# Low halves of the RWKV projection weight tiles computed on the Vector engine instead of GpSimd

A Trainium2 kernel in raw Bass, reviewed for correctness before it was run.

## The reference

~~~python
import math
import jax, jax.numpy as jnp
from jax import lax
import numpy as np
D_MODEL = 1024
BATCH = 1
SEQ = 512
DEPTH = 1
HEAD_DIM = 64
BRANCH_WIDTH = 8 * HEAD_DIM
RWKV_HEADS = BRANCH_WIDTH // HEAD_DIM
RWKV_WIDTH = BRANCH_WIDTH
RWKV_W_LORA = 64
RWKV_A_LORA = 64
RWKV_G_LORA = 128
RWKV_LN_EPS = 64e-5
NSA_HEADS = BRANCH_WIDTH // HEAD_DIM
NSA_KV_GROUPS = 2
NSA_WIDTH = BRANCH_WIDTH
NSA_KV_WIDTH = NSA_KV_GROUPS * HEAD_DIM
CMP_STRIDE = 16
CMP_LEN = 2 * CMP_STRIDE
CMP_HIDDEN = 256
SEL_BLOCK = 64
SEL_TOPK = 16
SEL_OVERLAP_W = (1.0, 2.0, 2.0, 2.0, 1.0)
SEL_FORCE_SCORE = 1e4
NSA_WINDOW = 512
Q_BLOCK = 128
SWA_HEADS = BRANCH_WIDTH // HEAD_DIM
SWA_KV_HEADS = 2
SWA_WIDTH = BRANCH_WIDTH
SWA_KV_WIDTH = SWA_KV_HEADS * HEAD_DIM
SWA_WINDOW = 128
REL_BUCKETS = 32
REL_MAX_DIST = 1024
FFN_HIDDEN = ((8 * D_MODEL + 3 * 256 - 1) // (3 * 256)) * 256
N_BRANCHES = 3
NORM_EPS = 1e-6
NEG_INF = -1e30
RWKV_COLS = 3 * RWKV_WIDTH + RWKV_W_LORA + RWKV_A_LORA + RWKV_G_LORA
NSA_COLS = NSA_WIDTH + 6 * NSA_KV_WIDTH + 3 * NSA_HEADS
SWA_COLS = SWA_WIDTH + 2 * SWA_KV_WIDTH
GATE_COLS = N_BRANCHES * D_MODEL
IN_COLS = RWKV_COLS + NSA_COLS + SWA_COLS + GATE_COLS
kernel_name = "hybrid_rwkv7_nsa_swa_gated_trunk"
def _split(x, sizes):
    idx = [int(v) for v in np.cumsum(sizes)[:-1]]
    return jnp.split(x, idx, axis=-1)
def rms_norm(x, g):
    xf = x.astype(jnp.float32)
    y = xf * lax.rsqrt(jnp.mean(xf * xf, axis=-1, keepdims=True) + NORM_EPS)
    return (y * g.astype(jnp.float32)).astype(x.dtype)
def t5_bucket(dist):
    n = jnp.maximum(dist, 0)
    max_exact = REL_BUCKETS // 2
    nf = jnp.maximum(n, 1).astype(jnp.float32)
    large = max_exact + (jnp.log(nf / max_exact) / math.log(REL_MAX_DIST / max_exact)
                         * (REL_BUCKETS - max_exact)).astype(jnp.int32)
    large = jnp.minimum(large, REL_BUCKETS - 1)
    return jnp.where(n < max_exact, n, large)
def rel_bias_2d(table, dist, groups):
    b = table[t5_bucket(dist)].astype(jnp.float32)
    return b.reshape(dist.shape + (groups, -1)).transpose(2, 3, 0, 1)
def masked_softmax(s, mask, sink=None):
    s = jnp.where(mask, s, NEG_INF)
    m = jnp.max(s, axis=-1, keepdims=True)
    if sink is not None:
        m = jnp.maximum(m, sink)
    p = jnp.where(mask, jnp.exp(s - m), 0.0)
    den = jnp.sum(p, axis=-1, keepdims=True)
    if sink is not None:
        den = den + jnp.exp(sink - m)
    return p / jnp.where(den > 0, den, 1.0)
def rwkv7_time_mix(p, mu, w0, w2, a0, a2, g2, k_k, k_a, r_k, ln_w, ln_b):
    B, T, _ = p.shape
    H, N = RWKV_HEADS, HEAD_DIM
    f32 = jnp.float32
    prev = jnp.pad(p, ((0, 0), (1, 0), (0, 0)))[:, :-1]
    p = p + (prev - p) * mu
    r, k, v, zw, za, zg = _split(p, (RWKV_WIDTH,) * 3 + (RWKV_W_LORA, RWKV_A_LORA, RWKV_G_LORA))
    w = -jax.nn.softplus(-(w0 + jnp.tanh(zw) @ w2).astype(f32)) - 0.5
    decay = jnp.exp(-jnp.exp(w))
    a = jax.nn.sigmoid((a0 + za @ a2).astype(f32))
    g = jax.nn.sigmoid(zg) @ g2
    kk = (k * k_k).astype(f32).reshape(B, T, H, N)
    kk = kk / jnp.maximum(jnp.sqrt(jnp.sum(kk * kk, axis=-1, keepdims=True)), 1e-12)
    k = k.astype(f32) * (1.0 + (a - 1.0) * k_a.astype(f32))
    def heads(z):
        return z.astype(f32).reshape(B, T, H, N)
    r_h, w_h, k_h, v_h, a_h = heads(r), heads(decay), heads(k), heads(v), heads(a)
    xs = tuple(jnp.swapaxes(z, 0, 1) for z in (r_h, w_h, k_h, v_h, -kk, kk * a_h))
    def step(S, inp):
        r_t, w_t, k_t, v_t, a_t, b_t = inp
        sa = jnp.einsum('bhij,bhj->bhi', S, a_t)
        S = S * w_t[:, :, None, :] + sa[..., None] * b_t[:, :, None, :] + v_t[..., None] * k_t[:, :, None, :]
        y = jnp.einsum('bhij,bhj->bhi', S, r_t)
        return S, y
    S0 = jnp.zeros((B, H, N, N), f32)
    _, y = lax.scan(step, S0, xs)
    y = jnp.swapaxes(y, 0, 1)
    mean = jnp.mean(y, axis=-1, keepdims=True)
    var = jnp.mean(jnp.square(y - mean), axis=-1, keepdims=True)
    y = ((y - mean) * lax.rsqrt(var + RWKV_LN_EPS)).reshape(B, T, RWKV_WIDTH)
    y = y * ln_w.astype(f32) + ln_b.astype(f32)
    bonus = jnp.sum(r_h * k_h * r_k.astype(f32), axis=-1, keepdims=True) * v_h
    y = y + bonus.reshape(B, T, RWKV_WIDTH)
    return (y * g.astype(f32)).astype(p.dtype)
def nsa_mix(p, pe_k, pe_v, ck_w1, ck_w2, cv_w1, cv_w2, rel_tbl):
    B, T, _ = p.shape
    G, R, N = NSA_KV_GROUPS, NSA_HEADS // NSA_KV_GROUPS, HEAD_DIM
    f32 = jnp.float32
    q, kc, vc, ks, vs, kw, vw, gl = _split(p, (NSA_WIDTH,) + (NSA_KV_WIDTH,) * 6 + (3 * NSA_HEADS,))
    nq = T // Q_BLOCK
    n_cmp = T // CMP_STRIDE - 1
    n_sel = T // SEL_BLOCK
    topk = min(SEL_TOPK, n_sel)
    sel_per_cmp = SEL_BLOCK // CMP_STRIDE
    def compress(z, pe, w1, w2):
        c = z.reshape(B, T // CMP_STRIDE, CMP_STRIDE, G, N)
        blk = jnp.concatenate([c[:, :-1], c[:, 1:]], axis=2) + pe[None, None, :, None, :]
        blk = blk.transpose(0, 3, 1, 2, 4).reshape(B, G, n_cmp, CMP_LEN * N)
        return jax.nn.gelu(blk @ w1) @ w2
    k_cmp = compress(kc, pe_k, ck_w1, ck_w2)
    v_cmp = compress(vc, pe_v, cv_w1, cv_w2)
    cmp_end = jnp.arange(n_cmp) * CMP_STRIDE + (CMP_LEN - 1)
    k_sel = ks.reshape(B, n_sel, SEL_BLOCK, G, N).transpose(0, 3, 1, 2, 4)
    v_sel = vs.reshape(B, n_sel, SEL_BLOCK, G, N).transpose(0, 3, 1, 2, 4)
    pad = ((0, 0), (NSA_WINDOW, 0), (0, 0), (0, 0))
    k_win = jnp.pad(kw.reshape(B, T, G, N), pad)
    v_win = jnp.pad(vw.reshape(B, T, G, N), pad)
    q_blk = (q * HEAD_DIM ** -0.5).reshape(B, nq, Q_BLOCK, G, R, N).transpose(1, 0, 3, 4, 2, 5)
    gates = jax.nn.sigmoid(gl.astype(f32)).reshape(B, nq, Q_BLOCK, 3, G, R).transpose(1, 0, 3, 4, 5, 2)
    tbl_g = rel_tbl.reshape(REL_BUCKETS, G, R).transpose(1, 0, 2).astype(f32)
    b_idx = jnp.arange(B)[:, None, None, None]
    g_idx = jnp.arange(G)[None, :, None, None]
    sel_ids = jnp.arange(n_sel)
    def one_block(args):
        qb, gb, blk = args
        t = blk * Q_BLOCK + jnp.arange(Q_BLOCK)
        dist_c = t[:, None] - cmp_end[None, :]
        s_c = jnp.einsum('bgrqd,bgcd->bgrqc', qb, k_cmp).astype(f32) + rel_bias_2d(rel_tbl, dist_c, G)
        p_c = masked_softmax(s_c, dist_c >= 0)
        o_c = jnp.einsum('bgrqc,bgcd->bgrqd', p_c.astype(v_cmp.dtype), v_cmp)
        imp = jnp.pad(jnp.sum(p_c, axis=2), ((0, 0), (0, 0), (0, 0), (1, sel_per_cmp)))
        imp = sum(wt * lax.slice_in_dim(imp, o, o + sel_per_cmp * (n_sel - 1) + 1, stride=sel_per_cmp, axis=3)
                  for o, wt in enumerate(SEL_OVERLAP_W))
        cur = (t // SEL_BLOCK)[:, None]
        sid = sel_ids[None, :]
        forced = (sid == 0) | (sid == cur) | (sid == cur - 1)
        score = jnp.where(forced, SEL_FORCE_SCORE, jnp.where(sid <= cur, imp, -1.0))
        _, sel = lax.top_k(score, topk)
        k_g = k_sel[b_idx, g_idx, sel].reshape(B, G, Q_BLOCK, topk * SEL_BLOCK, N)
        v_g = v_sel[b_idx, g_idx, sel].reshape(B, G, Q_BLOCK, topk * SEL_BLOCK, N)
        pos = (sel[..., None] * SEL_BLOCK + jnp.arange(SEL_BLOCK)).reshape(B, G, Q_BLOCK, topk * SEL_BLOCK)
        dist_s = t[None, None, :, None] - pos
        bias_s = jnp.moveaxis(tbl_g[g_idx, t5_bucket(dist_s)], -1, 2)
        s_s = jnp.einsum('bgrqd,bgqmd->bgrqm', qb, k_g).astype(f32) + bias_s
        p_s = masked_softmax(s_s, (dist_s >= 0)[:, :, None])
        o_s = jnp.einsum('bgrqm,bgqmd->bgrqd', p_s.astype(v_g.dtype), v_g)
        start = blk * Q_BLOCK
        k_w = lax.dynamic_slice_in_dim(k_win, start, Q_BLOCK + NSA_WINDOW, axis=1)
        v_w = lax.dynamic_slice_in_dim(v_win, start, Q_BLOCK + NSA_WINDOW, axis=1)
        spos = start - NSA_WINDOW + jnp.arange(Q_BLOCK + NSA_WINDOW)
        dist_w = t[:, None] - spos[None, :]
        mask_w = (dist_w >= 0) & (dist_w < NSA_WINDOW) & (spos[None, :] >= 0)
        s_w = jnp.einsum('bgrqd,bsgd->bgrqs', qb, k_w).astype(f32) + rel_bias_2d(rel_tbl, dist_w, G)
        p_w = masked_softmax(s_w, mask_w)
        o_w = jnp.einsum('bgrqs,bsgd->bgrqd', p_w.astype(v_w.dtype), v_w)
        gb = gb[..., None]
        out = gb[:, 0] * o_c + gb[:, 1] * o_s + gb[:, 2] * o_w
        return out.astype(qb.dtype)
    o = lax.map(one_block, (q_blk, gates, jnp.arange(nq)))
    return o.transpose(1, 0, 4, 2, 3, 5).reshape(B, T, NSA_WIDTH)
def swa_sink_mix(p, sinks, rel_tbl):
    B, T, _ = p.shape
    G, R, N, W = SWA_KV_HEADS, SWA_HEADS // SWA_KV_HEADS, HEAD_DIM, SWA_WINDOW
    f32 = jnp.float32
    q, k, v = _split(p, (SWA_WIDTH, SWA_KV_WIDTH, SWA_KV_WIDTH))
    nb = T // W
    q = (q * HEAD_DIM ** -0.5).reshape(B, nb, W, G, R, N)
    k = k.reshape(B, nb, W, G, N)
    v = v.reshape(B, nb, W, G, N)
    shift = ((0, 0), (1, 0), (0, 0), (0, 0), (0, 0))
    kb = jnp.concatenate([jnp.pad(k, shift)[:, :-1], k], axis=2)
    vb = jnp.concatenate([jnp.pad(v, shift)[:, :-1], v], axis=2)
    i = jnp.arange(W)
    j = jnp.arange(2 * W)
    dist = W + i[:, None] - j[None, :]
    valid_key = (jnp.arange(nb)[:, None] > 0) | (j[None, :] >= W)
    mask = ((dist >= 0) & (dist < W))[None] & valid_key[:, None, :]
    s = jnp.einsum('bnqgrd,bnkgd->bngrqk', q, kb).astype(f32) + rel_bias_2d(rel_tbl, dist, G)[None, None]
    sink = sinks.astype(f32).reshape(G, R)[None, None, :, :, None, None]
    pr = masked_softmax(s, mask[None, :, None, None], sink)
    o = jnp.einsum('bngrqk,bnkgd->bnqgrd', pr.astype(vb.dtype), vb)
    return o.reshape(B, T, SWA_WIDTH)
def setup_inputs(seed: int = 0) -> dict:
    key = jax.random.key(seed)
    ks = jax.random.split(key, 32)
    f32 = jnp.float32
    L, D = DEPTH, D_MODEL
    def nrm(k, shape, scale):
        return jax.random.normal(k, shape, f32) * scale
    def gain(k, shape):
        return 1.0 + nrm(k, shape, 0.1)
    return {
        "x": nrm(ks[0], (BATCH, SEQ, D), 1.0),
        "norm_pre_mix": gain(ks[1], (L, D)),
        "norm_post_mix": gain(ks[2], (L, D)),
        "norm_pre_ffn": gain(ks[3], (L, D)),
        "norm_post_ffn": gain(ks[4], (L, D)),
        "w_in": nrm(ks[5], (L, D, IN_COLS), D ** -0.5),
        "rwkv_mu": jax.random.uniform(ks[6], (L, RWKV_COLS), f32),
        "rwkv_w0": jax.random.uniform(ks[7], (L, RWKV_WIDTH), f32, -6.0, 0.0),
        "rwkv_w2": nrm(ks[8], (L, RWKV_W_LORA, RWKV_WIDTH), 0.5 * RWKV_W_LORA ** -0.5),
        "rwkv_a0": nrm(ks[9], (L, RWKV_WIDTH), 0.5),
        "rwkv_a2": nrm(ks[10], (L, RWKV_A_LORA, RWKV_WIDTH), RWKV_A_LORA ** -0.5),
        "rwkv_g2": nrm(ks[11], (L, RWKV_G_LORA, RWKV_WIDTH), RWKV_G_LORA ** -0.5),
        "rwkv_k_k": 0.85 + nrm(ks[12], (L, RWKV_WIDTH), 0.1),
        "rwkv_k_a": 1.0 + nrm(ks[13], (L, RWKV_WIDTH), 0.1),
        "rwkv_r_k": nrm(ks[14], (L, RWKV_HEADS, HEAD_DIM), 0.1),
        "rwkv_ln_w": gain(ks[15], (L, RWKV_WIDTH)),
        "rwkv_ln_b": nrm(ks[16], (L, RWKV_WIDTH), 0.02),
        "nsa_pe_k": nrm(ks[17], (L, CMP_LEN, HEAD_DIM), 0.1),
        "nsa_pe_v": nrm(ks[18], (L, CMP_LEN, HEAD_DIM), 0.1),
        "nsa_ck_w1": nrm(ks[19], (L, CMP_LEN * HEAD_DIM, CMP_HIDDEN), (CMP_LEN * HEAD_DIM) ** -0.5),
        "nsa_ck_w2": nrm(ks[20], (L, CMP_HIDDEN, HEAD_DIM), CMP_HIDDEN ** -0.5),
        "nsa_cv_w1": nrm(ks[21], (L, CMP_LEN * HEAD_DIM, CMP_HIDDEN), (CMP_LEN * HEAD_DIM) ** -0.5),
        "nsa_cv_w2": nrm(ks[22], (L, CMP_HIDDEN, HEAD_DIM), CMP_HIDDEN ** -0.5),
        "swa_sinks": nrm(ks[23], (L, SWA_HEADS), 1.0),
        "rel_bias": nrm(ks[24], (REL_BUCKETS, NSA_HEADS + SWA_HEADS), 0.5),
        "w_branch": nrm(ks[25], (L, N_BRANCHES, BRANCH_WIDTH, D), BRANCH_WIDTH ** -0.5),
        "w_out": nrm(ks[26], (L, D, D), D ** -0.5),
        "ffn_w_gate": nrm(ks[27], (L, D, FFN_HIDDEN), D ** -0.5),
        "ffn_w_up": nrm(ks[28], (L, D, FFN_HIDDEN), D ** -0.5),
        "ffn_w_down": nrm(ks[29], (L, FFN_HIDDEN, D), FFN_HIDDEN ** -0.5),
    }
def reference(x, norm_pre_mix, norm_post_mix, norm_pre_ffn, norm_post_ffn, w_in, rwkv_mu, rwkv_w0, rwkv_w2,
              rwkv_a0, rwkv_a2, rwkv_g2, rwkv_k_k, rwkv_k_a, rwkv_r_k, rwkv_ln_w, rwkv_ln_b, nsa_pe_k, nsa_pe_v,
              nsa_ck_w1, nsa_ck_w2, nsa_cv_w1, nsa_cv_w2, swa_sinks, rel_bias, w_branch, w_out,
              ffn_w_gate, ffn_w_up, ffn_w_down):
    B, T, D = x.shape
    rel_nsa = rel_bias[:, :NSA_HEADS]
    rel_swa = rel_bias[:, NSA_HEADS:]
    for l in range(DEPTH):
        h = rms_norm(x, norm_pre_mix[l])
        proj = h @ w_in[l]
        p_rwkv, p_nsa, p_swa, p_gate = _split(proj, (RWKV_COLS, NSA_COLS, SWA_COLS, GATE_COLS))
        o_rwkv = rwkv7_time_mix(p_rwkv, rwkv_mu[l], rwkv_w0[l], rwkv_w2[l], rwkv_a0[l], rwkv_a2[l],
                                rwkv_g2[l], rwkv_k_k[l], rwkv_k_a[l], rwkv_r_k[l], rwkv_ln_w[l], rwkv_ln_b[l])
        o_nsa = nsa_mix(p_nsa, nsa_pe_k[l], nsa_pe_v[l], nsa_ck_w1[l], nsa_ck_w2[l], nsa_cv_w1[l],
                        nsa_cv_w2[l], rel_nsa)
        o_swa = swa_sink_mix(p_swa, swa_sinks[l], rel_swa)
        gates = jax.nn.sigmoid(p_gate.astype(jnp.float32)).reshape(B, T, N_BRANCHES, D).astype(x.dtype)
        merged = (gates[:, :, 0] * (o_rwkv @ w_branch[l, 0])
                  + gates[:, :, 1] * (o_nsa @ w_branch[l, 1])
                  + gates[:, :, 2] * (o_swa @ w_branch[l, 2]))
        x = x + rms_norm(merged @ w_out[l], norm_post_mix[l])
        h = rms_norm(x, norm_pre_ffn[l])
        f = (jax.nn.silu(h @ ffn_w_gate[l]) * (h @ ffn_w_up[l])) @ ffn_w_down[l]
        x = x + rms_norm(f, norm_post_ffn[l])
    return x
_drawn_inputs = setup_inputs
def setup_inputs(seed=0):
    import zlib
    import numpy as np
    out = dict(_drawn_inputs(seed))
    spreads = {}
    factors = {'rwkv_w2': 3.267, 'rwkv_ln_b': 4.282, 'nsa_pe_k': 8.0, 'swa_sinks': 3.431}
    for name, (base, spread) in spreads.items():
        noise = np.random.default_rng([zlib.crc32(name.encode()), seed]).standard_normal(out[name].shape)
        drawn = base * np.exp(spread * noise) if base else spread * noise
        out[name] = __import__('jax').numpy.asarray(drawn.astype(out[name].dtype))
    for name, factor in factors.items():
        out[name] = (out[name] * factor).astype(out[name].dtype)
    return out
~~~

## The kernel before

This version passed the check below.

Parts that the change does not touch are left out, as marked.

~~~python
import numpy as np
import concourse.bass as bass
from concourse import mybir
F32 = mybir.dt.float32
F32R = mybir.dt.float32r
ALU = mybir.AluOpType
ACT = mybir.ActivationFunctionType
AX = mybir.AxisListType
T, D, P = 512, 1024, 128
HD, NH = 64, 8
BW = NH * HD
KC = D // P
RW_COLS, NSA_COLS, SWA_COLS = 3 * BW + 256, BW + 6 * 128 + 3 * NH, BW + 256
NSA0, SWA0 = RW_COLS, RW_COLS + NSA_COLS
GATE0 = SWA0 + SWA_COLS
FFN = 2816
NF = FFN // P
NCMP = T // 16 - 1
WIN = 128
C = 64
CH = 256
NEG = -1e30
EPS, LN_EPS = 1e-6, 64e-5
BUCKET0 = list(range(16)) + [16, 21, 27, 35, 46, 59, 77, 99, 128, 166, 216, 280, 363, 470]
PAR = {}
# ... lines 26 to 33 left out
CON = {}
# ... lines 35 to 39 left out
NCON, NCONP = _col, 384
# ... lines 41 to 66 left out
JOBS = []
for _n in range(14):
    JOBS.append(("rwkv", _n, 0, 8))
NS0 = len(JOBS)
for _n in range(11):
    JOBS.append(("nsa", _n, 0, 8))
# ... lines 73 to 75 left out
GS = 3
NGA = 1
# ... lines 78 to 83 left out
NGG = 3
# ... lines 85 to 99 left out
ND = NF
for _n in range(ND):
    JOBS.append(("down", _n, 0, 8))
NJ = len(JOBS)
NRAW, NSPL = 4, 2
POOL_HI = [n for n in range(NS0, MERGE0) if not CMP0 <= n < CMP1 + NGG]
SPILLED = [n for n in range(SW0, GC0) if JOBS[n][0] != "cmp"]
NSTAGE = 2
LOADS = [2 if (j[0] in ("nsa", "swa") and j[1] < 4) or (j[0] == "branch" and j[1] % 3) else 1 for j in JOBS]
HOME = {OUT0 + 2: NSPL, OUT0 + 3: NSPL + 1, OUT0 + 4: NSPL + 2, OUT0 + 5: NSPL + 3, FF0: NSPL, FF0 + 1: NSPL + 1,
        DN0 + 18: NSPL + 4, DN0 + 19: NSPL + 5}
FREE = {OUT0 + 2: OUT0, OUT0 + 3: OUT0, OUT0 + 4: OUT0, OUT0 + 5: OUT0, OUT0 + 6: OUT0 + 1, OUT0 + 7: OUT0 + 2,
# ... lines 112 to 123 left out
def loaded_value(n):
    return 16 * sum(LOADS[m] for m in range(n % NRAW, n + 1, NRAW))
FILL = []
PT_UP = len(FILL); FILL += [3, 3, 3, 3, 8]
PT_CP = []
for _cp in range(4):
    PT_CP.append(len(FILL)); FILL += [5 if _cp == 0 else 2, 4, 4] + [0] * 4 + [1, 1, 1, 1, 1, 4]
_left = 8 * (CMP0 - NS0) - sum(FILL)
assert _left >= 0, _left
PT_GN = len(FILL); FILL += [3, _left - 3, 16, 16, 8, 8 * (NGG - 1)]
STEPS = []
# ... lines 135 to 137 left out
NSA_STEPS = len(STEPS)
for _i in range(4):
    STEPS += [("swa", _i, _j, 2) for _j in range(4)]
NST = len(STEPS)
PT_ATT = len(FILL); FILL += [2] * NSA_STEPS + [1] * (NST - NSA_STEPS) + [0] * 3
_ends = np.cumsum([j[3] for j in JOBS[NS0:MERGE0]])
PT_SPLIT = len(FILL); FILL += [_ends[-1] - sum(FILL)]
DONE = []
_k = 0
for _f in FILL:
    _k += _f
    DONE.append(NS0 + int(np.sum(_ends <= _k)))
assert DONE[-1] == MERGE0
FILLED = np.cumsum(FILL)
ATT_JOB = NS0 + int(np.sum(_ends - 8 < FILLED[PT_ATT - 1] + 8))
assert all(j[3] == 8 for j in JOBS[ATT_JOB - 1:MERGE0])
def keys_of(step):
    kind, i, j, b = STEPS[step]
# ... lines 156 to 160 left out
GROUP_END = [max(n for n in range(NST) if group_of_step(n) == o) for o in range(8)]
def build(nc, x, w_in, w_branch, w_out, w_gate, w_up, w_down, w2, a2, g2, ck1, ck2, cv1, cv2, sinks, rel_bias,
# ... lines 163 to 173 left out
    CONP = per.take("CONP", [P, NCONP])
    PARC = per.take("PARC", [P, NPAR1 + NPAR2])
    MISC = per.take("MISC", [P, 96])
    RINV = per.take("RINV", [P, T])
    SQ = per.take("SQ", [P, 2, T])
    SSUM = per.take("SSUM", [P, T])
    WRAW = per.take("WRAW", [P, NRAW, 8, P])
    WHI = per.take("WHI", [P, NSPL, 8, P], F32R)
    WLO = per.take("WLO", [P, NSPL, 8, P], F32R)
    HHI = per.take("HHI", [P, KC, T], F32R)
    HLO = per.take("HLO", [P, KC, T], F32R)
    Z = per.at
    KB = 1024
    def at(name, kb, shape, dt=F32):
        return Region(Z + int(kb * KB)).take(name, shape, dt)
    RW = at("RW", 0, [P, 14, T])
    CUM = at("CUM", 28, [P, 4, T])
    AA = at("AA", 36, [P, 4, T])
    KK = at("KK", 44, [P, 4, T])
    AR = at("AR", 52, [P, 4, 2, P])
    BK = at("BK", 56, [P, 4, 2, P])
    BKT = at("BKT", 60, [P, 2, 4, P])
    SV = at("SV", 64, [P, 2, BW])
    G = at("G", 68, [P, 2, NH, P])
    AL = at("AL", 76, [P, NH, C])
    AM = at("AM", 78, [P, 2, NH, C])
    XS = at("XS", 82, [P, NH, C])
    XC = at("XC", 84, [P, NH, C])
    UI = at("UI", 86, [P, NH, C])
# ... lines 203 to 205 left out
    ST = at("ST", 100, [P, 2, 4, C])
    MASK = at("MASK", 102, [P, NCON - NCONP])
    WA = at("WA", 108.5, [P, BW])
    PSH = at("PSH", 52, [P, 2, T + 1])
    DSH = at("DSH", 57, [P, T])
    TMP = at("TMP", 60, [P, 4, T])
    XTOK0 = at("XTOK0", 76, [P, 4, D])
    PRAW = at("PRAW", 52, [P, 2, P])
    NQ = at("NQ", 110.5, [P, 10, T])
    GL = at("GL", 130.5, [P, T])
    SELT = [at("SELT0", 130.5, [NH, 4, P]), at("SELT1", 58, [NH, 4, P])]
    O = at("O", 0, [P, 3, 4, T])
    VT = at("VT", 24, [P, 3, 4, P])
    SWQ = at("SWQ", 30, [P, 6, T])
    TBS = at("TBS", 42, [P, NH, 256])
    EB = at("EB", 50, [P, 3, 2, T])
    PTB = at("PTB", 62, [P, 2, 2, T])
    TB = at("TB", 74, [P, NH, T])
    GATES = at("GATES", 90, [P, 15, T])
    XHI = at("XHI", 90, [P, 2, 16, 2 * NCMP], F32R)
    XLO = at("XLO", 98, [P, 2, 16, 2 * NCMP], F32R)
    XF = at("XF", 52, [P, 16, 2 * NCMP])
    small = Region(Z + int(118.5 * KB))
    HGT = small.take("HGT", [P, 4, 2 * NCMP])
    KCT = small.take("KCT", [P, NCMP])
    GLT = small.take("GLT", [P, 4, 3 * NH])
    CW2 = small.take("CW2", [P, 2, 2, C])
    ECB = small.take("ECB", [P, 2, 4, 32])
    HG = at("HG", 70, [2 * NCMP, 2, CH])
    HT = at("HT", 72, [2 * NCMP, 2, CH])
    VCZ = at("VCZ", 108.5, [P, 4, 2, C])
    assert small.at <= Z + int(122.5 * KB)
    OHI = at("OHI", 24, [P, 3, 4, T], F32R)
    OLO = at("OLO", 48, [P, 3, 4, T], F32R)
    MHI = at("MHI", 0, [P, KC, T], F32R)
    MLO = at("MLO", 72, [P, KC, T], F32R)
    MT = at("MT", 122, [P, 2, T])
    DSH2 = at("DSH2", 126, [P, 2, T])
    XTOK = at("XTOK", 24, [P, 4, D])
    XWHI = at("XWHI", 40, [P, 4, 8, P], F32R)
    XWLO = at("XWLO", 56, [P, 4, 8, P], F32R)
    GPM = at("GPM", 16, [P, D])
    OX = at("OX", 100, [P, 2, D])
    X1TOK = at("X1TOK", 116, [P, 4, D])
    DHI = at("DHI", 0, [P, NF, T], F32R)
    DLO = at("DLO", 44, [P, NF, T], F32R)
    FT = at("FT", 88, [P, 6, T])
    YWHI = at("YWHI", 88, [P, 2, 8, P], F32R)
    YWLO = at("YWLO", 96, [P, 2, 8, P], F32R)
    GPF = at("GPF", 112, [P, D])
    OTOK = Region(Z - 32 * KB).take("OTOK", [P, 4, D])
    HOT = at("HOT", 24, [33, 1024])
    TBL = at("TBL", 28, [33, 16])
    VR = at("VR", 29, [8, 1024])
    SNK = MISC[:, 0:8]
    EPSC = MISC[:, 8:10]
    PCS = MISC[:, 10:18]
    STAT = MISC[:, 18:42].rearrange("p (a b) -> p a b", b=6)
    CMAX, CWT = MISC[:, 42:50], MISC[:, 50:58]
    NSNK = MISC[:, 72:80]
    FSS, FSTD, FBIAS, FRINV = (MISC[:, a:b] for a, b in ((46, 54), (54, 58), (58, 62), (62, 66)))
    OSS, OSTD, OBIAS, ORINV, XSS, XRINV = (MISC[:, a:b] for a, b in (
        (18, 26), (26, 30), (30, 34), (34, 38), (38, 42), (42, 46)))
    DIAG = SSUM[:, :].rearrange("p (t n) -> p t n", t=4)
# ... lines 270 to 276 left out
    bias_rows = nc.dram_tensor("bias_rows", (8, 1024), F32, kind="Internal").ap()
    spilled = nc.dram_tensor("spilled", (len(SPILLED), P, T), F32, kind="Internal").ap()
# ... lines 279 to 281 left out
    psum = [nc.alloc_psum_tensor(f"ps{n}", [P, T], F32) for n in range(8)]
    DB, R = psum[0:2], psum[2:8]
# ... lines 284 to 288 left out
    def x1_block(h, k):
        return psum[(2, 3, 0, 1, 2, 3, 4, 6)[4 * h + k // 2]][:, 256 * (k % 2):256 * (k % 2) + 256]
    def split_of(n):
        s = slot_of(n)
        if s < NSPL:
# ... lines 294 to 297 left out
    sem = lambda name: nc.alloc_semaphore(name)
    con_in, x_in, par_in, wsmall_in, hot_in = sem("con_in"), sem("x_in"), sem("par_in"), sem("wsmall_in"), sem("hot_in")
    tb_in, tbs_in, g2_in, cw2_in, rows_out = sem("tb_in"), sem("tbs_in"), sem("g2_in"), sem("cw2_in"), sem("rows_out")
    w_loaded = [sem(f"w_loaded{s}") for s in range(NRAW)]
    spill_out = [sem(f"spill_out{e}") for e in range(NSTAGE)]
    swq_in, gates_in = sem("swq_in"), [sem(f"gates_in{s}") for s in range(2)]
    w_hi, w_lo, dense_done, dense_evac = sem("w_hi"), sem("w_lo"), sem("dense_done"), sem("dense_evac")
    prow_T, prow_ok, rel_mm, rel_ok, rel_tbl = sem("prow_T"), sem("prow_ok"), sem("rel_mm"), sem("rel_ok"), sem("rel_tbl")
    rel_in, sc_used = sem("rel_in"), sem("sc_used")
# ... lines 307 to 374 left out
    def raw_of(n):
        slot = WRAW[:, n % NRAW, 0:width_of(n), :]
        wide = {"cmp": CH, "out": T, "down": T}.get(JOBS[n][0])
        return slot.rearrange("p k n -> p (k n)").rearrange("p (k n) -> p k n", n=wide) if wide else slot
    class Chain:
        def __init__(self, eng, name):
            self.eng, self.sem, self.n = eng, nc.alloc_semaphore(name), 0
# ... lines 382 to 390 left out
    with block:
        @block.sync
        def _(sp):
# ... lines 394 to 396 left out
            for n in range(FF0):
                if n < 2:
                    sp.wait_ge((x_in, xtok_in)[n], 16)
                if n - 4 in SPILLED:
                    sp.wait_ge(dense_evac, group_of(n - 4) + 1)
                    sp.dma_start(spilled[SPILLED.index(n - 4)], stage(n - 4)).then_inc(spill_sem(n - 4), 16)
                if n == ATT_JOB + 3:
                    sp.wait_ge(gn_ok, 4)
                    spilled_before(sp, SW0 + 6)
                    sp.dma_start(SWQ[:, :, :], spilled[0:6].rearrange("b p t -> p b t")).then_inc(swq_in, 16)
                for d in range(GS, KC):
                    if n == MERGE0 + max(1, 3 * (d - 2)):
                        sp.wait_ge(pv_mm, NSA_STEPS)
                        if d >= 5:
                            sp.wait_ge(mt_ok, d - 4)
                        spilled_before(sp, GC0)
                        at0, e0 = 3 * d % 15, 6 + 3 * (d - GS)
                        sp.dma_start(GATES[:, at0:at0 + 3, :], spilled[e0:e0 + 3].rearrange("b p t -> p b t"))\
                            .then_inc(gates_in[(d - GS) % 2], 16)
                if n >= NRAW:
                    sp.wait_ge(w_lo, n - NRAW + 1)
                for part, cols, src in job_sources(n):
                    sp.dma_start(raw_of(n)[part, :, cols], src).then_inc(w_loaded[n % NRAW], 16)
            sp.wait_ge(dense_done, OUT0)
            sp.dma_start(XTOK[:, :, :], x.rearrange("(t p) d -> p t d", p=P)).then_inc(xtok_in, 16)
            sp.dma_start(GPM[:, :], bass.AP(par1.tensor, par1.offset + P * PAR["g_post_mix"], [[0, P], [1, D]])).then_inc(gpm_in, 16)
            wg, wu = (w.rearrange("(k p) n -> p k n", p=P) for w in (w_gate, w_up))
            with sp.Fori(0, NF // 2) as i:
                for u in range(4):
                    n = FF0 + u
                    sp.wait_ge(w_lo, i * 4 + (n - NRAW + 1))
                    sp.dma_start(WRAW[:, n % NRAW, :, :],
                                 (wg, wu)[u % 2][:, :, bass.ds(i * (2 * P) + P * (u // 2), P)])\
                        .then_inc(w_loaded[n % NRAW], 16)
            sp.dma_start(GPF[:, :], bass.AP(par1.tensor, par1.offset + P * PAR["g_post_ffn"], [[0, P], [1, D]])).then_inc(gpf_in, 16)
            for n in range(DN0, NJ):
                sp.wait_ge(w_lo, n - NRAW + 1)
                for part, cols, src in job_sources(n):
                    sp.dma_start(raw_of(n)[part, :, cols], src).then_inc(w_loaded[n % NRAW], 16)
            for t in range(4):
                for dh in range(2):
                    sp.wait_ge((fin_pool, fin_dve)[dh], t + 1)
                    cols = slice(T * dh, T * dh + T)
                    sp.dma_start(out.rearrange("(t p) d -> p t d", p=P)[:, t, cols], OTOK[:, t, cols])\
                        .then_inc(out_stored, 16)
            sp.wait_ge(out_stored, 128)
        @block.gpsimd
        def _(pool):
            pool.memset(TBL[:, :], NEG).then_inc(rel_tbl, 1)
            pool.wait_ge(rel_tbl, 1)
            pool.dma_start(TBL[0:32, :], rel_bias).then_inc(rel_in, 16)
            def lo_part(n, chunks):
                hi, lo = split_of(n)
                return pool.tensor_tensor(lo[:, 0:chunks, :], WRAW[:, n % NRAW, 0:chunks, :],
                                          hi[:, 0:chunks, :].bitcast(F32), ALU.subtract)
            def hi_part(n, k0, k1):
                return pool.tensor_copy(WHI[:, n % NSPL, k0:k1, :], WRAW[:, n % NRAW, k0:k1, :])
            def whole_tile(n):
                if n in POOL_HI:
                    pool.wait_ge(w_loaded[n % NRAW], loaded_value(n))
                    pool.wait_ge(dense_done, n - NSPL + 1)
                    hi_part(n, 0, width_of(n)).then_inc(w_hi, 1)
                pool.wait_ge(w_hi, n + 1)
                lo_part(n, width_of(n)).then_inc(w_lo, 1)
            for n in range(ATT_JOB):
                whole_tile(n)
            split = {"at": int(_ends[ATT_JOB - NS0 - 1]), "pieces": 0}
            def split_upto(count):
                while split["at"] < min(count, int(_ends[-1])):
                    n = NS0 + int(np.sum(_ends <= split["at"]))
                    k = 8 - (int(_ends[n - NS0]) - split["at"])
                    if k == 0:
                        pool.wait_ge(w_loaded[n % NRAW], loaded_value(n))
                        pool.wait_ge(dense_done, n - NSPL + 1)
                    hi = hi_part(n, k, k + 2)
                    split["pieces"] += 1
                    if k < 6:
                        hi.then_inc(hi_piece, 1)
                        pool.wait_ge(hi_piece, split["pieces"] - (n - ATT_JOB))
                    else:
                        hi.then_inc(w_hi, 1)
                        pool.wait_ge(w_hi, n + 1)
                    lo = pool.tensor_tensor(WLO[:, n % NSPL, k:k + 2, :], WRAW[:, n % NRAW, k:k + 2, :],
                                            WHI[:, n % NSPL, k:k + 2, :].bitcast(F32), ALU.subtract)
                    if k == 6:
                        lo.then_inc(w_lo, 1)
                    split["at"] += 2
            pool.wait_ge(gn_ok, 4)
            pool.memset(VCZ[:, :, :, :], 0.0).then_inc(zero_ok, 1)
            pool.wait_ge(glt_ok, 1)
            pool.memset(ECB[:, :, :, :], 0.0).then_inc(zero_ok, 1)
            def weigh(n):
                kind, i, j, b = STEPS[n]
                pool.wait_ge(rd_ok, n + 1)
                if kind == "cmp":
                    nc_ = 8 * i + 7
                    e = ECB[:, :, :, :].rearrange("p g j c -> p (g j) c")[:, :, 0:nc_]
                    pool.tensor_tensor(e, e, CWT.unsqueeze(2).broadcast_to([P, NH, nc_]), ALU.mult).then_inc(p_ok, 1)
                    return
                for g in range(2):
                    e, rd = EB[:, n % 3, g, 0:keys_of(n)], STAT[:, n % 4, 4 + g:5 + g]
                    if kind == "nsa":
                        at0 = NH * (1 + b) + j + 4 * g
                        last = pool.tensor_scalar(e, e, rd, GLT[:, i, at0:at0 + 1], ALU.mult, ALU.mult)
                    else:
                        last = pool.tensor_scalar(e, e, rd, None, ALU.mult)
                last.then_inc(p_ok, 1)
            for n in range(NST + 3):
                if n < NST and STEPS[n][0] == "swa":
                    pool.wait_ge(p_T, n - 2)
                    pool.tensor_copy(EB[:, n % 3, :, keys_of(n):keys_of(n) + 1],
                                     NSNK[:, STEPS[n][2]:NH:4].unsqueeze(2)).then_inc(snk_ok, 1)
                if 1 <= n < NST + 1:
                    weigh(n - 1)
                split_upto(int(FILLED[PT_ATT + n]) + 8)
            split_upto(int(_ends[-1]))
            for n in range(MERGE0, FF0):
                whole_tile(n)
            for u in range(4):
                if u == 2:
                    pool.wait_ge(xtok_in, 32)
                    for n in range(8):
                        t, cols = n // 2, slice(T * (n % 2), T * (n % 2) + T)
                        pool.wait_ge(ox_ok, n + 1)
                        pool.tensor_tensor(X1TOK[:, t, cols], OX[:, t % 2, cols], XTOK[:, t, cols], ALU.add).then_inc(x1_ok, 1)
                pool.wait_ge(w_hi, FF0 + u + 1)
                lo_part(FF0 + u, 8).then_inc(w_lo, 1)
            with pool.Fori(0, NF // 2 - 1) as i:
                for u in range(4, 8):
                    pool.wait_ge(w_hi, i * 4 + (FF0 + u + 1))
                    lo_part(FF0 + u, 8).then_inc(w_lo, 1)
            for n in range(DN0, NJ):
                pool.wait_ge(w_hi, n + 1)
                lo_part(n, 8).then_inc(w_lo, 1)
            for t in range(4):
                pool.wait_ge(dn_ox, 2 * t + 1)
                pool.tensor_tensor(OTOK[:, t, 0:T], OTOK[:, t, 0:T], X1TOK[:, t, 0:T], ALU.add).then_inc(fin_pool, 1)
        @block.scalar
        def _(act):
# ... lines 536 to 540 left out
            def hi_part(n):
                act.wait_ge(w_loaded[n % NRAW], loaded_value(n))
                if n >= NSPL:
                    act.wait_ge(dense_done, slot_free(n))
                if n in (CMP0, MERGE0):
                    act.wait_ge(w_hi, n)
                act.activation(split_of(n)[0][:, 0:width_of(n), :], WRAW[:, n % NRAW, 0:width_of(n), :],
                               ACT.Copy).then_inc(w_hi, 1)
            act.wait_ge(prow_ok, 2)
            for k in range(KC):
# ... lines 551 to 567 left out
            act.activation(SQ[:, 0, :], R[4][:, :], ACT.Sqrt, scale=1.0 / D, bias=EPSC[:, 0:1]).then_inc(norm_std, 1)
            for n in range(2, NS0):
                hi_part(n)
                if n == 5:
# ... lines 572 to 661 left out
            act.dma_start(TBS[:, :, :], bass.AP(rows, 640, [[1, P], [1024, NH], [1, 256]])).then_inc(tbs_in, 16)
            act.wait_ge(dense_evac, group_of(NS0 + 10) + 1)
            act.activation(GL[:, :], GL[:, :], ACT.Sigmoid).then_inc(gl_ok, 1)
            act.wait_ge(vtok_T, 1)
# ... lines 666 to 763 left out
            def hi_loop(n, i, chunks):
                act.wait_ge(w_loaded[n % NRAW], i * 16 + loaded_value(n))
                act.wait_ge(dense_done, i * 4 + (n - NSPL + 1))
                act.activation(WHI[:, n % NSPL, 0:chunks, :], WRAW[:, n % NRAW, 0:chunks, :],
                               ACT.Copy).then_inc(w_hi, 1)
            def ffn_act(f, i):
                act.wait_ge(ff_gate, i * 2 + (f + 1))
# ... lines 771 to 812 left out
        def _(dve):
# ... lines 814 to 824 left out
                if kind in ("nsa", "swa") and i < 4:
                    dst = NQ[:, i, :] if kind == "nsa" else stage(n)
                    dve.wait_ge(dense_done, n + 1)
                    ins = dve.scalar_tensor_tensor(out=dst, in0=DB[group_of(n) % 2][:, :], scalar=HD ** -0.5,
                                                   in1=RINV[:, :], op0=ALU.mult, op1=ALU.mult)
                elif kind == "nsa":
                    ins = evac_rinv(n, NQ[:, i, :] if i < 10 else GL[:, :])
                elif kind == "swa":
                    ins = evac_rinv(n, stage(n))
                elif kind == "gate":
                    ins = evac_rinv(n, stage(n) if n in SPILLED else GATES[:, i, :])
                elif kind == "cmp":
                    if part == 3:
                        gelu(n, i)
                    return
                ins.then_inc(dense_evac, 1)
            def gelu(n, kv):
                dve.wait_ge(dense_done, n + 1)
                dve.tensor_copy(HG[:, kv, :], R[5][0:2 * NCMP, 0:CH]).then_inc(cmp_read, 1)
                dve.wait_ge(cmp_read, kv + 1)
                link(dve.tensor_tensor(HT[:, kv, :], HG[:, kv, :], HG[:, kv, :], ALU.mult))
                link(dve.tensor_scalar(HT[:, kv, :], HT[:, kv, :], 0.044715, 1.0, ALU.mult, ALU.add))
                dve.tensor_tensor(HT[:, kv, :], HT[:, kv, :], HG[:, kv, :], ALU.mult).then_inc(hg_u, 1)
                dve.wait_ge(hg_t, kv + 1)
                link(dve.scalar_tensor_tensor(out=HG[:, kv, :], in0=HT[:, kv, :], scalar=1.0, in1=HG[:, kv, :],
                                              op0=ALU.add, op1=ALU.mult))
                dve.tensor_scalar(HG[:, kv, :], HG[:, kv, :], 0.5, None, ALU.mult).then_inc(hg_ok, 1)
            def evacs(point):
                while NS0 + state["evac"] < DONE[point]:
                    n = NS0 + state["evac"]
                    if n == CMP0:
                        chain.settle()
                    evac(n)
                    state["evac"] += 1
            dve.memset(EPSC[:, 0:1], EPS)
            dve.memset(EPSC[:, 1:2], LN_EPS).then_inc(eps_ok, 1)
            dve.wait_ge(con_in, 16)
            dve.wait_ge(prow_T, 1)
            dve.tensor_copy(PARC[:, 0:NPAR1], R[4][:, 0:NPAR1]).then_inc(prow_ok, 1)
            dve.tensor_copy(PARC[:, NPAR1:NPAR1 + NPAR2], R[5][:, 0:NPAR2]).then_inc(prow_ok, 1)
            dve.wait_ge(prow_ok, 2)
            for k in range(KC):
                dve.wait_ge(xsq_ok, k + 1)
                dve.scalar_tensor_tensor(out=HLO[:, k, :], in0=R[k % 4][:, :], scalar=par("g_pre_mix", k),
                                         in1=HHI[:, k, :].bitcast(F32), op0=ALU.mult, op1=ALU.subtract).then_inc(xlo_ok, 1)
                if k == 0:
                    dve.tensor_copy(SSUM[:, :], SQ[:, 0, :]).then_inc(xsum_ok, 1)
                else:
                    dve.wait_ge(xsum_ok, k)
                    dve.tensor_tensor(SSUM[:, :], SSUM[:, :], SQ[:, k % 2, :], ALU.add).then_inc(xsum_ok, 1)
            dve.wait_ge(norm_std, 1)
            link(dve.reciprocal(RINV[:, :], SQ[:, 0, :]))
            dve.wait_ge(prow_T, 1)
            link(dve.memset(PSH[:, :, 0:1], 0.0))
            for n in range(NS0):
                cur = PSH[:, n % 2, 1:T + 1]
                dve.wait_ge(dense_done, n + 1)
                ins = dve.tensor_tensor(cur, DB[n % 2][:, :], RINV[:, :], ALU.mult)
                ins.then_inc(dense_evac, 1)
                dve.wait_ge(dense_evac, n + 1)
                link(dve.tensor_tensor(DSH[:, :], PSH[:, n % 2, 0:T], cur, ALU.subtract))
                dve.scalar_tensor_tensor(out=RW[:, n, :], in0=DSH[:, :], scalar=par("mu", n), in1=cur,
                                         op0=ALU.mult, op1=ALU.add).then_inc(mixed_ok, 1)
                if n == 1:
                    dve.wait_ge(rel_mm, 1)
                    dve.tensor_copy(VR[:, 0:512], R[0][0:8, :])
                    dve.tensor_copy(VR[:, 512:640], R[1][0:8, 0:128])
                    dve.tensor_copy(VR[:, 640:1024], R[2][0:8, 0:384]).then_inc(rel_ok, 1)
                if n == 7:
                    dve.wait_ge(mixed_ok, 8)
                    for m in range(4):
                        dve.tensor_scalar(KK[:, m, :], RW[:, 4 + m, :], par("k_k", m), None, ALU.mult).then_inc(kk_raw, 1)
                if n == 11:
                    dve.wait_ge(kk_std, 1)
                    link(dve.tensor_scalar(SSUM[0:NH, :], SSUM[0:NH, :], 1e-12, None, ALU.max))
                    dve.reciprocal(SSUM[0:NH, :], SSUM[0:NH, :]).then_inc(kk_rinv, 1)
            dve.wait_ge(kk_bc, 1)
            dve.wait_ge(kk_raw, 4)
            for m in range(4):
                dve.scalar_tensor_tensor(out=KK[:, m, :], in0=R[m][:, :], scalar=-1.0, in1=KK[:, m, :],
                                         op0=ALU.mult, op1=ALU.mult).then_inc(kk_ok, 1)
            dve.wait_ge(hot_in, 48)
            for m in range(4):
                if m >= 2:
                    evacs(PT_UP + m)
                dve.wait_ge(sig_ok, 2 * m + 2)
                link(dve.tensor_scalar(CUM[:, m, :], CUM[:, m, :], -float(np.exp(-0.5)), None, ALU.mult))
                dve.tensor_tensor_scan(CUM[:, m, :], mask("reset", T), CUM[:, m, :], 0.0, ALU.mult, ALU.add)\
                   .then_inc(cum_ok, 1)
                do(dve.tensor_scalar(DSH[:, :], AA[:, m, :], 1.0, par("k_a", m), ALU.subtract, ALU.mult))
                if m == 0:
                    dve.wait_ge(kk_ok, 4)
                chain.settle()
                do(dve.scalar_tensor_tensor(out=RW[:, 4 + m, :], in0=DSH[:, :], scalar=1.0, in1=RW[:, 4 + m, :],
                                              op0=ALU.add, op1=ALU.mult))
                link(dve.scalar_tensor_tensor(out=AA[:, m, :], in0=KK[:, m, :], scalar=-1.0, in1=AA[:, m, :],
                                              op0=ALU.mult, op1=ALU.mult))
            evacs(PT_UP + 4)
            dve.memset(ST[:, :, :, :], 0.0).then_inc(st_ok, 1)
            def two(ap):
                return ap.rearrange("p m (c t) -> p m c t", c=2)
            def scaled_bk(cp):
                at0 = slice(cp * P, (cp + 1) * P)
                dve.wait_ge(exp_ok, 2 * cp + 2)
                if cp:
                    dve.wait_ge(bkt_T, cp)
                do(dve.tensor_tensor(BK[:, :, :, 0:C], two(AA[:, :, at0]), two(E2[:, :, :]), ALU.mult))
                do(dve.tensor_tensor(BK[:, :, :, C:P], two(RW[:, 4:8, at0]), two(E2[:, :, :]), ALU.mult))
            blocks = lambda ap: ap.rearrange("p (a b) -> p a b", b=C)
            every = lambda name: mask(name, C).unsqueeze(1).broadcast_to([P, NH, C])
            eyes = mask("eye", C).unsqueeze(1).broadcast_to([P, 4, C])
            scaled_bk(0)
            for cp in range(4):
                pt = PT_CP[cp]
                s = slice(cp * P, (cp + 1) * P)
                if cp:
# ... lines 941 to 1016 left out
            for kv in range(2):
                dve.wait_ge(dense_evac, group_of(NS0 + 10) + 1)
                pe = PARC[:, PAR["pe"] + 32 * kv:PAR["pe"] + 32 * kv + 32]
                for l in range(2):
# ... lines 1021 to 1029 left out
                link(dve.tensor_copy(XHI[:, kv, :, :], XF[:, :, :]))
                dve.tensor_tensor(XLO[:, kv, :, :], XF[:, :, :], XHI[:, kv, :, :].bitcast(F32), ALU.subtract)\
                   .then_inc(xsplit_ok, 1)
                dve.wait_ge(xsplit_ok, kv + 1)
# ... lines 1034 to 1078 left out
            def scores(n):
# ... lines 1080 to 1083 left out
                if kind == "cmp":
# ... lines 1085 to 1099 left out
                    link(dve.tensor_scalar(CMAX, CMAX, -1e25, None, ALU.max))
                    dve.tensor_tensor(e, e, CMAX.unsqueeze(2).broadcast_to([P, NH, nc_]), ALU.subtract).then_inc(sc_ok, 2)
                    return
                w, tiles = keys_of(n), TB if kind == "nsa" else TBS
# ... lines 1104 to 1134 left out
            def split_o(b, m):
                dve.wait_ge(ohi_ok, 4 * b + m + 1)
                dve.tensor_tensor(OLO[:, b, m, :], O[:, b, m, :], OHI[:, b, m, :].bitcast(F32), ALU.subtract)\
                   .then_inc(olo_ok, 1)
            for b in range(3):
# ... lines 1140 to 1144 left out
            for d in range(KC):
# ... lines 1146 to 1164 left out
                dve.wait_ge(mhi_ok, d + 1)
                dve.tensor_tensor(MLO[:, d, :], MT[:, d % 2, :], MHI[:, d, :].bitcast(F32), ALU.subtract).then_inc(mlo_ok, 1)
            dve.wait_ge(mlo_ok, KC)
            dve.wait_ge(o_sq, 4)
# ... lines 1169 to 1179 left out
            def h2_low(h):
                for k in range(KC):
                    dve.wait_ge(h2hi_ok, 8 * h + 2 * (k // 2) + 2)
                    cols = slice(256 * h, 256 * h + 256)
                    dve.scalar_tensor_tensor(out=HLO[:, k, cols], in0=x1_block(h, k), scalar=par("g_pre_ffn", k),
                                             in1=HHI[:, k, cols].bitcast(F32), op0=ALU.mult, op1=ALU.subtract).then_inc(h2lo_ok, 1)
            x_out(0)
            x_out(1)
# ... lines 1188 to 1198 left out
            with dve.Fori(0, NF // 2) as i:
                for f in range(2):
# ... lines 1201 to 1212 left out
                    dve.tensor_tensor(DLO[:, bass.ds(i * 2 + f, 1), :], FT[:, b + 2, :],
                                      DHI[:, bass.ds(i * 2 + f, 1), :].bitcast(F32), ALU.subtract).then_inc(ff_lo, 1)
                    dve.wait_ge(ff_lo, i * 2 + (f + 1))
            dve.wait_ge(dn_sq, 4)
# ... lines 1217 to 1228 left out
        def _(pe):
            dense = {"n": 0, "k": 0}
            def rhs(n, k):
# ... lines 1232 to 1237 left out
                return HHI[:, k, :], HLO[:, k, :]
            def product(dst, n, k, hi, lo, start, stop):
                s = n % NSPL
                pe.matmul(dst, WHI[:, s, k, :], hi, start=start, stop=False)
                pe.matmul(dst, WHI[:, s, k, :], lo, start=False, stop=False)
                return pe.matmul(dst, WLO[:, s, k, :], hi, start=False, stop=stop)
            def cmp_product(n, k, hi, lo, start, stop):
                dst, cols = R[5][0:2 * NCMP, 0:CH], slice(2 * k, 2 * k + 2)
                whi, wlo = (w[:, n % NSPL, cols, :].rearrange("p k n -> p (k n)") for w in (WHI, WLO))
                pe.matmul(dst, hi, whi, start=start, stop=False)
                pe.matmul(dst, lo, whi, start=False, stop=False)
                return pe.matmul(dst, hi, wlo, start=False, stop=stop)
            def steps(count):
                for _ in range(count):
# ... lines 1252 to 1254 left out
                    if k == 0:
                        pe.wait_ge(w_lo, n + 1)
                        if g >= 2 and kind != "cmp":
                            pe.wait_ge(dense_evac, g - 1)
# ... lines 1259 to 1264 left out
                    if n == 0:
                        pe.wait_ge(xlo_ok, k + 1)
                    hi, lo = rhs(n, k)
                    if kind == "cmp":
                        last = cmp_product(n, k, hi, lo, part == 0 and k == 0, part == 3 and k == 3)
                    else:
                        last = product(DB[g % 2][:, :], n, k, hi, lo, k == 0, k == chunks - 1)
                    dense["k"] += 1
                    if k == chunks - 1:
# ... lines 1274 to 1307 left out
            last.then_inc(kk_ss, 1)
            steps(8 * (NS0 - 11))
            pe.wait_ge(kk_rinv, 1)
            pe.wait_ge(selt_in, 16)
# ... lines 1312 to 1560 left out
            def out_product(dst, j, kk, t, start, stop):
                k, cols = 2 * (j % 4) + kk, slice(t * P, (t + 1) * P)
                whi, wlo = (w.rearrange("p k n -> p (k n)")[:, T * kk:T * kk + T] for w in split_of(OUT0 + j))
                pe.matmul(dst, MHI[:, k, cols], whi, start=start, stop=False)
                pe.matmul(dst, MLO[:, k, cols], whi, start=False, stop=False)
# ... lines 1566 to 1570 left out
            for j in range(4):
                pe.wait_ge(w_lo, OUT0 + j + 1)
                for kk in range(2):
                    pe.wait_ge(mlo_ok, 2 * j + kk + 1)
# ... lines 1575 to 1578 left out
            for t in range(4):
                for j in range(4, 8):
                    if t == 0:
                        pe.wait_ge(w_lo, OUT0 + j + 1)
                    for kk in range(2):
                        last = out_product(out_bank(t, 1)[:, :], j, kk, t, j == 4 and kk == 0, j == 7 and kk == 1)
# ... lines 1585 to 1592 left out
            def first_half_tile(u, h):
                hi, lo = split_of(FF0 + u)
                cols = slice(256 * h, 256 * h + 256)
                for k in range(KC):
                    if u == 0 and h:
                        pe.wait_ge(h2lo_ok, 8 + k + 1)
                    pe.matmul(DB4[u][:, cols], hi[:, k, :], HHI[:, k, cols], start=k == 0, stop=False)
                    pe.matmul(DB4[u][:, cols], hi[:, k, :], HLO[:, k, cols], start=False, stop=False)
                    last = pe.matmul(DB4[u][:, cols], lo[:, k, :], HHI[:, k, cols], start=False, stop=k == KC - 1)
                return last
            def ffn_tile(i, f, u):
                n = FF0 + 2 * f + u
                pe.wait_ge(w_lo, i * 4 + (n + 1))
                for k in range(8):
                    last = product(DB4[2 * f + u][:, :], n, k, HHI[:, k, :], HLO[:, k, :], k == 0, k == 7)
                last.then_inc(dense_done, 1)
            pe.wait_ge(h2lo_ok, 8)
            for u in range(2):
                pe.wait_ge(w_lo, FF0 + u + 1)
                first_half_tile(u, 0)
            pe.wait_ge(x1_ok, 6)
# ... lines 1614 to 1627 left out
            def down_product(t, j, kk, start, stop):
                k, cols, dst = 2 * (j % 11) + kk, slice(t * P, (t + 1) * P), down_bank(t, j // 11)[:, :]
                whi, wlo = (w.rearrange("p k n -> p (k n)")[:, T * kk:T * kk + T] for w in split_of(DN0 + j))
                pe.matmul(dst, DHI[:, k, cols], whi, start=start, stop=False)
                pe.matmul(dst, DLO[:, k, cols], whi, start=False, stop=False)
                return pe.matmul(dst, DHI[:, k, cols], wlo, start=False, stop=stop)
            for j in range(18):
                pe.wait_ge(w_lo, DN0 + j + 1)
                if j < 11:
                    pe.wait_ge(ff_lo, 2 * j + 2)
# ... lines 1638 to 1641 left out
            for t in range(4):
                for j in range(18, ND):
                    if t == 0:
                        pe.wait_ge(w_lo, DN0 + j + 1)
                    for kk in range(2):
                        last = down_product(t, j, kk, False, j == ND - 1 and kk == 1)
                last.then_inc(dn_t, 1)
def kernel(**inputs):
# ... lines 1650 to 1668 left out
    args = [nc.dram_tensor(name, value.shape, F32, kind="ExternalInput").ap() for name, value in arrays.items()]
    out = nc.dram_tensor("out_0", (T, D), F32, kind="ExternalOutput").ap()
# ... lines 1671 to 1674 left out
~~~

## The change

Each weight tile is split into a rounded high part and a residual low part, so that three float32r matmuls reproduce an fp32 product. The change takes the residuals of RWKV tiles 2 to 13 off GpSimd and puts them into the Vector engine's evacuation loop, where tile n+2 is prepared after tile n has been evacuated and mixed. GpSimd still prepares tiles 0 and 1. It then waits until all fourteen low parts exist and resumes at `NS0`. The aim is to shorten the weight path of the first phase, because the slower elementwise engine no longer handles every tile there.

~~~diff
--- before.py
+++ after.py
@@ -457,9 +457,12 @@
                     pool.wait_ge(dense_done, n - NSPL + 1)
                     hi_part(n, 0, width_of(n)).then_inc(w_hi, 1)
                 pool.wait_ge(w_hi, n + 1)
                 lo_part(n, width_of(n)).then_inc(w_lo, 1)
-            for n in range(ATT_JOB):
+            whole_tile(0)
+            whole_tile(1)
+            pool.wait_ge(w_lo, NS0)
+            for n in range(NS0, ATT_JOB):
                 whole_tile(n)
             split = {"at": int(_ends[ATT_JOB - NS0 - 1]), "pieces": 0}
             def split_upto(count):
                 while split["at"] < min(count, int(_ends[-1])):
@@ -873,8 +876,12 @@
                     dve.wait_ge(xsum_ok, k)
                     dve.tensor_tensor(SSUM[:, :], SSUM[:, :], SQ[:, k % 2, :], ALU.add).then_inc(xsum_ok, 1)
             dve.wait_ge(norm_std, 1)
             link(dve.reciprocal(RINV[:, :], SQ[:, 0, :]))
+            def low_part(n):
+                hi, lo = split_of(n)
+                dve.wait_ge(w_hi, n + 1)
+                dve.tensor_tensor(lo, WRAW[:, n % NRAW, :, :], hi.bitcast(F32), ALU.subtract).then_inc(w_lo, 1)
             dve.wait_ge(prow_T, 1)
             link(dve.memset(PSH[:, :, 0:1], 0.0))
             for n in range(NS0):
                 cur = PSH[:, n % 2, 1:T + 1]
@@ -884,8 +891,10 @@
                 dve.wait_ge(dense_evac, n + 1)
                 link(dve.tensor_tensor(DSH[:, :], PSH[:, n % 2, 0:T], cur, ALU.subtract))
                 dve.scalar_tensor_tensor(out=RW[:, n, :], in0=DSH[:, :], scalar=par("mu", n), in1=cur,
                                          op0=ALU.mult, op1=ALU.add).then_inc(mixed_ok, 1)
+                if n + 2 < NS0:
+                    low_part(n + 2)
                 if n == 1:
                     dve.wait_ge(rel_mm, 1)
                     dve.tensor_copy(VR[:, 0:512], R[0][0:8, :])
                     dve.tensor_copy(VR[:, 512:640], R[1][0:8, 0:128])
~~~

## The check

The check is the build for the chip, then a run in the instruction-level simulator with its race detector on. The run must end, and the outputs must be finite and agree with the reference within bounds. The ways it can end:

A. it passes
B. a data race: two accesses to the same memory (SBUF, PSUM or DRAM) that nothing orders, a PSUM bank conflict among them
C. a semaphore race: a wait that different increments can meet, or an increment or clear that is not ordered with a wait and can change what the wait sees
D. deadlock or hang: instructions wait on each other for ever, whether the build finds the cycle, the simulator stops, or the run times out
E. NaN or inf turns up in an output or on the way
F. wrong values: finite, but they differ from the reference by more than the check allows
G. a read of memory that was never written or still holds another tile's data, or an access out of bounds
H. the build refuses the kernel: no space, an operand or instruction that the hardware rules do not allow, or a check of the builder such as low-precision accumulation
I. the chip stops the program with an error

## The review, before the run

**Increment count.** `w_lo` receives two increments from Pool (tiles 0 and 1). `low_part(n + 2)` runs for n = 0..11, which is twelve increments for tiles 2..13. The total is 14, so `pool.wait_ge(w_lo, NS0)` is reachable, and tile 14 brings the value to 15 as PE expects.

**WLO slots.** `low_part(n+2)` writes slot n % 2, last read by PE in tile n. DVE has already passed `dve.wait_ge(dense_done, n + 1)`. Safe.

**WRAW and WHI.** DVE reads them after `dve.wait_ge(w_hi, n + 1)`. ACT's `hi_part` waited for the load first. The refill of a raw slot waits for `w_lo` at n-NRAW+1, so it follows both reads if the count identifies the tile.

**Handover from DVE to Pool.** Pool's first `w_hi` increment, for tile 14, follows `w_lo >= 14`. That includes DVE's tile 13, which waited for `w_hi >= 14`. Both semaphores are ordered here.

**Handover from Pool to DVE.** `w_lo` now has two producers, and each consumer takes value n+1 to mean tile n.
- Pool's tile 1 waits only for `w_hi >= 2`.
- DVE's tile 2 waits for `dense_done >= 1` and `w_hi >= 3`.
- `w_hi = 3` comes from ACT's `hi_part(2)`, which waits for the load of tile 2 and for slot 0 to be free, apparently `dense_done >= 1`.
- `dense_done = 1` means PE passed `w_lo >= 1`, which proves Pool's tile 0 and says nothing about tile 1.

With numbers: w_lo = 1 after tile 0, and PE finishes tile 0. If Pool is late on tile 1, DVE finishes tile 2 and raises w_lo to 2. PE's `pe.wait_ge(w_lo, n + 1)` for n = 1 then passes while `WLO` slot 1 is unfinished.

SP's wait before loading tile 5 is also `w_lo >= 2`. It could refill `WRAW` slot 1 while Pool still reads it.

In likely timing Pool is well ahead and the values are right. Nothing shown orders the two increments, however. The Trainium skill's "Trainium Architecture — The Big Picture" says engines run separate instruction streams and synchronise only through semaphores, so being early is not an ordering.

The kernel guards the same situation on `w_hi` with `if n in (CMP0, MERGE0): act.wait_ge(w_hi, n)`. DVE has no matching wait for `w_lo >= 2`.

One path could close this. If the hidden PE code starts tile 1 before the norm matmul, `norm_std` would carry `w_lo >= 2` to DVE. The norm gates the first evacuation, so it probably comes right after tile 0.

Tile 3 and later are covered. `hi_part(3)` needs `dense_done >= 2`, after PE's wait for tile 1.

**Deadlock.** `low_part(n+2)` needs ACT's `hi_part(n+2)`, which needs `dense_done >= n+1`, already seen by DVE. The load of tile n+2 needs w_lo >= n-1, also past.
- `low_part` comes after the `mixed_ok` increment and before the `rel_mm`, `kk_raw` and `kk_std` sections.
- A cycle would arise, for example, if ACT waited for `kk_raw` before `hi_part(9)`, or for `mixed_ok` 13 before `hi_part(13)`.
- Those ACT lines are hidden. Such early waits seem unlikely.

**Shapes and dtypes.** RWKV jobs have eight chunks, so the full `[P, 8, P]` slices match. `hi.bitcast(F32)` and float32r outputs from DVE are used elsewhere. The subtraction is unchanged, so numerics should hold. No new PSUM access and no unwritten read appears.

**Least trust:** DVE's `low_part(2)` increment against Pool's `whole_tile(1)` increment, and the waits for `w_lo >= 2`.

Chances: A 0.24, B 0.07, C 0.56, D 0.08, E 0.01, F 0.01, G 0.01, H 0.02, I 0.00.

Forecast: C

## The result

The version failed with a semaphore race.

~~~text
SemaphoreRace: DVE (I-2518) increments semaphore 120:w_lo from 2 to 3 and is not ordered after SP (I-144)'s wait for it >= 2, which can be met by Pool (I-522) (incremented it to 2) and also by this update: on hardware the wait may pass after either.
~~~

## The repair

A later version passed the same check. Against the failing version:

~~~diff
--- before.py
+++ after.py
@@ -873,18 +873,20 @@
                 if k == 0:
                     dve.tensor_copy(SSUM[:, :], SQ[:, 0, :]).then_inc(xsum_ok, 1)
                 else:
                     dve.wait_ge(xsum_ok, k)
                     dve.tensor_tensor(SSUM[:, :], SSUM[:, :], SQ[:, k % 2, :], ALU.add).then_inc(xsum_ok, 1)
             dve.wait_ge(norm_std, 1)
             link(dve.reciprocal(RINV[:, :], SQ[:, 0, :]))
             def low_part(n):
                 hi, lo = split_of(n)
+                if n == 2:
+                    dve.wait_ge(w_lo, 2)
                 dve.wait_ge(w_hi, n + 1)
                 dve.tensor_tensor(lo, WRAW[:, n % NRAW, :, :], hi.bitcast(F32), ALU.subtract).then_inc(w_lo, 1)
             dve.wait_ge(prow_T, 1)
             link(dve.memset(PSH[:, :, 0:1], 0.0))
             for n in range(NS0):
                 cur = PSH[:, n % 2, 1:T + 1]
                 dve.wait_ge(dense_done, n + 1)
                 ins = dve.tensor_tensor(cur, DB[n % 2][:, :], RINV[:, :], ALU.mult)
                 ins.then_inc(dense_evac, 1)
~~~

## Why

**The fault.** `w_lo` is a counter, and every consumer takes the value n+1 to mean that the low part of tile n is finished. Before the change Pool made every increment in tile order, so the count identified the tile. After the change Pool makes the first two with `whole_tile(0)` and `whole_tile(1)`. DVE makes the next twelve with `low_part(n + 2)`, and nothing makes DVE's first increment wait for Pool's second.

**The instructions named.** SP loads tile n after `sp.wait_ge(w_lo, n - NRAW + 1)`. With `NRAW` = 4 the awaited value 2 belongs to n = 5, whose load goes into raw slot 1, the slot of tile 1. Pool's increment to 2 is `whole_tile(1)`. DVE's increment from 2 to 3 is `low_part(2)`, called in trip n = 0 of the evacuation loop.

**What DVE waited for.** Before that increment DVE has passed `dve.wait_ge(dense_done, n + 1)` with n = 0 and `dve.wait_ge(w_hi, n + 1)` with n = 2. The first says that PE finished tile 0, for which PE needed only `w_lo >= 1`. The second speaks of high parts. Pool's tile 1 itself waits only for `w_hi >= 2`. Nothing printed places it before DVE's increment, and the message speaks against an ordering in the lines left out.

**The other order.** Pool finishes tile 0 and the count is 1. PE finishes tile 0 and DVE completes tile 2 while Pool is late on tile 1. The count reaches 2 with tiles 0 and 2 done, and SP's wait passes for the wrong increment. In the simulated run Pool came first. The detector objects because the other order was possible.

**The repair.** Only two lines differ: `if n == 2:` and `dve.wait_ge(w_lo, 2)`. At that wait DVE has made no increment of `w_lo`, so only Pool's tiles 0 and 1 can meet it. DVE's first increment therefore always comes after both, and value 2 can only come from Pool's tile 1. Tiles 3 to 13 follow in DVE's program order, so one wait is enough.

This is a cure: the missing dependency is now enforced. It does not make DVE wait for SP. It orders the two increments, and the passing run shows that the detector accepts that.

The wait adds no cycle, since Pool's tile 1 depends on `w_hi >= 2` and not on this DVE loop.

`pool.wait_ge(w_lo, NS0)` was already in the failing version. It orders the handover back from DVE to Pool and has nothing to do with this message.

**Not settled.** Only SP's wait is named. From the printed code PE's `pe.wait_ge(w_lo, n + 1)` for tile 1 looks exposed in the same way, but no report shows it. A run in which Pool is late was not shown either.

## On a chip

It could do harm if Pool fell behind: PE could use `WLO` slot 1 before tile 1's low part was complete, and SP could refill raw slot 1 under Pool's read, giving wrong values without an error. This rests on the code and on the Trainium skill's page "Trainium Architecture — The Big Picture", which says that engines run in parallel and synchronise only through semaphores. Whether Pool would ever be that late on a chip is not run.

## The review in hindsight

The forecast was right. The deciding step was to ask what `dense_done = 1` proves: "proves Pool's tile 0 and says nothing about tile 1". From there the review counted to SP's load of tile 5, the very wait the tool named, and it found the missing wait: "DVE has no matching wait for `w_lo >= 2`." That wait is the repair.

One step is flawed: "Tile 3 and later are covered. `hi_part(3)` needs `dense_done >= 2`, after PE's wait for tile 1." That PE wait is `w_lo >= 2`, which the review had just shown could be met by DVE's tile 2. It therefore did not prove that Pool's tile 1 was done, and the later counts inherit the same doubt. Only DVE's program order after the added wait covers them.

## What to carry to other kernels

When the work behind a counting semaphore is split between two engines, the count stops naming the item unless each handover is ordered. Check every handover in both directions: the new producer's first increment must wait until the old producer's last one has arrived. A wait on a related semaphore does not help unless its own chain implies that last increment, and a wait that is itself ambiguous does not prove that increment for anything further down.
